# State-space phase: scan write-back moved from the Vector engine to GpSimd, and staging of the transposed matrices moved from GpSimd to the Scalar engine

A Trainium2 kernel in raw Bass, reviewed for correctness before it was run.

## The reference

~~~python
import math
import jax
import jax.numpy as jnp
from jax import lax
import numpy as np
D_MODEL = 1024
BATCH = 1
SEQ = 2048
DEPTH = 1
DEC_BATCH = 8
DEC_SEQ = 8
PAST_LEN = 16384
PAGE_SIZE = 128
N_MIXERS = 2
SSM_WIDTH = D_MODEL // 2
SSM_GROUP = 16
SSM_GROUPS = SSM_WIDTH // SSM_GROUP
SSM_STATE = 64
SGU_WIDTH = D_MODEL
SGU_HEADS = 8
SGU_HEAD_DIM = SGU_WIDTH // SGU_HEADS
CHUNK = 128
N_EXPERT_GROUPS = 4
EXPERTS_PER_GROUP = 4
N_EXPERTS = N_EXPERT_GROUPS * EXPERTS_PER_GROUP
TOP_K = 2
D_EXPERT = D_MODEL // 4
EPS = 1e-6
kernel_name = "hybrid_s5_sgu_hmoe_step"
def rmsnorm(x, g):
    xf = x.astype(jnp.float32)
    y = xf * lax.rsqrt(jnp.mean(xf * xf, axis=-1, keepdims=True) + EPS)
    return (y * g.astype(jnp.float32)).astype(x.dtype)
def layernorm(x, g, b):
    xf = x.astype(jnp.float32)
    xc = xf - jnp.mean(xf, axis=-1, keepdims=True)
    y = xc * lax.rsqrt(jnp.mean(xc * xc, axis=-1, keepdims=True) + EPS)
    return (y * g.astype(jnp.float32) + b.astype(jnp.float32)).astype(x.dtype)
def _linear_recurrence_combine(e1, e2):
    a1r, a1i, b1r, b1i = e1
    a2r, a2i, b2r, b2i = e2
    return (a2r * a1r - a2i * a1i,
            a2r * a1i + a2i * a1r,
            a2r * b1r - a2i * b1i + b2r,
            a2r * b1i + a2i * b1r + b2i)
def ssm_mixer(x, s0_re, s0_im, w_in, lam_re, lam_im, log_step, b_re, b_im, c_re, c_im, d, w_out):
    f32 = jnp.float32
    nb, ns, _ = x.shape
    u = (x @ w_in).astype(f32).reshape(nb, ns, SSM_GROUPS, SSM_GROUP)
    lr = lam_re.astype(f32)
    li = lam_im.astype(f32)
    dt = jnp.exp(log_step.astype(f32))[:, None]
    mag = jnp.exp(lr * dt)
    ang = li * dt
    lb_re = mag * jnp.cos(ang)
    lb_im = mag * jnp.sin(ang)
    den = lr * lr + li * li
    nr = lb_re - 1.0
    coef_re = (nr * lr + lb_im * li) / den
    coef_im = (lb_im * lr - nr * li) / den
    br = b_re.astype(f32)
    bi = b_im.astype(f32)
    bb_re = coef_re[..., None] * br - coef_im[..., None] * bi
    bb_im = coef_re[..., None] * bi + coef_im[..., None] * br
    bu_re = jnp.einsum('bsgc,gpc->bsgp', u, bb_re)
    bu_im = jnp.einsum('bsgc,gpc->bsgp', u, bb_im)
    s0r = s0_re.astype(f32)
    s0i = s0_im.astype(f32)
    bu_re = bu_re.at[:, 0].add(lb_re * s0r - lb_im * s0i)
    bu_im = bu_im.at[:, 0].add(lb_re * s0i + lb_im * s0r)
    a_re = jnp.broadcast_to(lb_re, bu_re.shape)
    a_im = jnp.broadcast_to(lb_im, bu_im.shape)
    _, _, st_re, st_im = lax.associative_scan(
        _linear_recurrence_combine, (a_re, a_im, bu_re, bu_im), axis=1)
    y = (jnp.einsum('gcp,bsgp->bsgc', c_re.astype(f32), st_re)
         - jnp.einsum('gcp,bsgp->bsgc', c_im.astype(f32), st_im)
         + d.astype(f32) * u)
    y = jax.nn.gelu(y.reshape(nb, ns, SSM_WIDTH)).astype(x.dtype)
    a = y @ w_out
    out = a[..., :D_MODEL] * jax.nn.sigmoid(a[..., D_MODEL:])
    return out, st_re[:, -1], st_im[:, -1]
def sgu_mixer(x, w_in, norm_g, norm_b, w_s, b_s, w_out, chunk_len):
    nb, ns, _ = x.shape
    h = jax.nn.gelu(x @ w_in)
    u, v = jnp.split(h, 2, axis=-1)
    v = layernorm(v, norm_g, norm_b)
    L = chunk_len
    vc = v.reshape(nb, ns // L, L, SGU_HEADS, SGU_HEAD_DIM)
    mask = jnp.tril(jnp.ones((L, L), dtype=bool))
    wm = jnp.where(mask, w_s[:, :L, :L], jnp.zeros((), w_s.dtype))
    z = jnp.einsum('hts,bnshd->bnthd', wm, vc) + b_s[:, :L].T[None, None, :, :, None]
    z = z.reshape(nb, ns, SGU_WIDTH)
    return (u * z) @ w_out, v
def hier_moe(x, w_rg, w_re, w_gate, w_up, w_down):
    nb, ns, dm = x.shape
    xt = x.reshape(nb * ns, dm)
    nt = xt.shape[0]
    rows = jnp.arange(nt)
    pg = jax.nn.softmax((xt @ w_rg).astype(jnp.float32), axis=-1)
    g_idx = jnp.argmax(pg, axis=-1)
    g_w = pg[rows, g_idx]
    le = (xt @ w_re).astype(jnp.float32).reshape(nt, N_EXPERT_GROUPS, EXPERTS_PER_GROUP)
    pe = jax.nn.softmax(le[rows, g_idx], axis=-1)
    top_w, top_i = lax.top_k(pe, TOP_K)
    top_w = top_w / jnp.sum(top_w, axis=-1, keepdims=True)
    eid = g_idx[:, None] * EXPERTS_PER_GROUP + top_i
    combine = jnp.sum(jax.nn.one_hot(eid, N_EXPERTS, dtype=jnp.float32)
                      * (g_w[:, None] * top_w)[..., None], axis=1)
    h = jax.nn.silu(jnp.einsum('td,edf->tef', xt, w_gate)) * jnp.einsum('td,edf->tef', xt, w_up)
    h = h * combine.astype(h.dtype)[..., None]
    return jnp.einsum('tef,efd->td', h, w_down).reshape(nb, ns, dm)
def _normal(k, shape, scale):
    return scale * jax.random.normal(k, shape, jnp.float32)
def setup_inputs(seed: int = 0) -> dict:
    key = jax.random.key(seed)
    ks = jax.random.split(key, 32)
    f32 = jnp.float32
    n = jnp.arange(SSM_STATE, dtype=f32)
    return {
        "x_prompt": _normal(ks[0], (BATCH, SEQ, D_MODEL), 1.0),
        "x_sample": _normal(ks[1], (DEC_BATCH, DEC_SEQ, D_MODEL), 1.0),
        "state_ssm_re": _normal(ks[2], (DEC_BATCH, SSM_GROUPS, SSM_STATE), 0.1),
        "state_ssm_im": _normal(ks[3], (DEC_BATCH, SSM_GROUPS, SSM_STATE), 0.1),
        "norm_mix": 1.0 + _normal(ks[4], (DEPTH, D_MODEL), 0.05),
        "norm_ffn": 1.0 + _normal(ks[5], (DEPTH, D_MODEL), 0.05),
        "norm_final": 1.0 + _normal(ks[6], (D_MODEL,), 0.05),
        "ssm_w_in": _normal(ks[7], (D_MODEL, SSM_WIDTH), D_MODEL ** -0.5),
        "ssm_lambda_re": -0.5 + _normal(ks[8], (SSM_GROUPS, SSM_STATE), 0.01),
        "ssm_lambda_im": math.pi * n[None, :] + _normal(ks[9], (SSM_GROUPS, SSM_STATE), 0.01),
        "ssm_log_step": jax.random.uniform(ks[10], (SSM_GROUPS,), f32, math.log(1e-3), math.log(1e-1)),
        "ssm_b_re": _normal(ks[11], (SSM_GROUPS, SSM_STATE, SSM_GROUP), (2 * SSM_GROUP) ** -0.5),
        "ssm_b_im": _normal(ks[12], (SSM_GROUPS, SSM_STATE, SSM_GROUP), (2 * SSM_GROUP) ** -0.5),
        "ssm_c_re": _normal(ks[13], (SSM_GROUPS, SSM_GROUP, SSM_STATE), (2 * SSM_STATE) ** -0.5),
        "ssm_c_im": _normal(ks[14], (SSM_GROUPS, SSM_GROUP, SSM_STATE), (2 * SSM_STATE) ** -0.5),
        "ssm_d": 1.0 + _normal(ks[15], (SSM_GROUPS, SSM_GROUP), 0.1),
        "ssm_w_out": _normal(ks[16], (SSM_WIDTH, 2 * D_MODEL), SSM_WIDTH ** -0.5),
        "sgu_w_in": _normal(ks[17], (D_MODEL, 2 * SGU_WIDTH), D_MODEL ** -0.5),
        "sgu_norm_g": 1.0 + _normal(ks[18], (SGU_WIDTH,), 0.05),
        "sgu_norm_b": _normal(ks[19], (SGU_WIDTH,), 0.02),
        "sgu_w_s": _normal(ks[20], (SGU_HEADS, CHUNK, CHUNK), CHUNK ** -0.5),
        "sgu_b_s": 1.0 + _normal(ks[21], (SGU_HEADS, CHUNK), 0.1),
        "sgu_w_out": _normal(ks[22], (SGU_WIDTH, D_MODEL), SGU_WIDTH ** -0.5),
        "moe_router_group": _normal(ks[23], (DEPTH, D_MODEL, N_EXPERT_GROUPS), D_MODEL ** -0.5),
        "moe_router_expert": _normal(ks[24], (DEPTH, D_MODEL, N_EXPERTS), D_MODEL ** -0.5),
        "moe_w_gate": _normal(ks[25], (DEPTH, N_EXPERTS, D_MODEL, D_EXPERT), D_MODEL ** -0.5),
        "moe_w_up": _normal(ks[26], (DEPTH, N_EXPERTS, D_MODEL, D_EXPERT), D_MODEL ** -0.5),
        "moe_w_down": _normal(ks[27], (DEPTH, N_EXPERTS, D_EXPERT, D_MODEL), D_EXPERT ** -0.5),
    }
def reference(x_prompt, x_sample, state_ssm_re, state_ssm_im, norm_mix, norm_ffn, norm_final,
              ssm_w_in, ssm_lambda_re, ssm_lambda_im, ssm_log_step, ssm_b_re, ssm_b_im,
              ssm_c_re, ssm_c_im, ssm_d, ssm_w_out,
              sgu_w_in, sgu_norm_g, sgu_norm_b, sgu_w_s, sgu_b_s, sgu_w_out,
              moe_router_group, moe_router_expert, moe_w_gate, moe_w_up, moe_w_down):
    xp = x_prompt
    xs = x_sample
    ssm_re_prompt = ssm_im_prompt = ssm_re_sample = ssm_im_sample = sgu_v_sample = None
    for i in range(DEPTH):
        hp = rmsnorm(xp, norm_mix[i])
        hs = rmsnorm(xs, norm_mix[i])
        if i % N_MIXERS == 0:
            zero_state = jnp.zeros((xp.shape[0], SSM_GROUPS, SSM_STATE), jnp.float32)
            mp, ssm_re_prompt, ssm_im_prompt = ssm_mixer(
                hp, zero_state, zero_state, ssm_w_in, ssm_lambda_re, ssm_lambda_im, ssm_log_step,
                ssm_b_re, ssm_b_im, ssm_c_re, ssm_c_im, ssm_d, ssm_w_out)
            ms, ssm_re_sample, ssm_im_sample = ssm_mixer(
                hs, state_ssm_re, state_ssm_im, ssm_w_in, ssm_lambda_re, ssm_lambda_im, ssm_log_step,
                ssm_b_re, ssm_b_im, ssm_c_re, ssm_c_im, ssm_d, ssm_w_out)
        else:
            mp, _ = sgu_mixer(hp, sgu_w_in, sgu_norm_g, sgu_norm_b, sgu_w_s, sgu_b_s, sgu_w_out, CHUNK)
            ms, sgu_v_sample = sgu_mixer(hs, sgu_w_in, sgu_norm_g, sgu_norm_b, sgu_w_s, sgu_b_s,
                                         sgu_w_out, DEC_SEQ)
        xp = xp + mp
        xs = xs + ms
        xp = xp + hier_moe(rmsnorm(xp, norm_ffn[i]), moe_router_group[i], moe_router_expert[i],
                           moe_w_gate[i], moe_w_up[i], moe_w_down[i])
        xs = xs + hier_moe(rmsnorm(xs, norm_ffn[i]), moe_router_group[i], moe_router_expert[i],
                           moe_w_gate[i], moe_w_up[i], moe_w_down[i])
    y_prompt = rmsnorm(xp, norm_final)
    y_sample = rmsnorm(xs, norm_final)
    return (y_prompt, y_sample, ssm_re_prompt, ssm_im_prompt, ssm_re_sample, ssm_im_sample, sgu_v_sample)
_drawn_inputs = setup_inputs
def setup_inputs(seed=0):
    import zlib
    import numpy as np
    out = dict(_drawn_inputs(seed))
    spreads = {}
    factors = {}
    for name, (base, spread) in spreads.items():
        noise = np.random.default_rng([zlib.crc32(name.encode()), seed]).standard_normal(out[name].shape)
        drawn = base * np.exp(spread * noise) if base else spread * noise
        out[name] = jnp.asarray(drawn.astype(out[name].dtype))
    for name, factor in factors.items():
        out[name] = (out[name] * factor).astype(out[name].dtype)
    return out
~~~

## The kernel before

This version passed the check below.

Parts that the change does not touch are left out, as marked.

~~~python
from contextlib import ExitStack
import concourse.bass as bass
from concourse import mybir
F32 = mybir.dt.float32
I32 = mybir.dt.int32
U32 = mybir.dt.uint32
F32R = mybir.dt.float32r
ALU = mybir.AluOpType
ACT = mybir.ActivationFunctionType
AX = mybir.AxisListType.X
ds = bass.ds
P = 128
D = 1024
SEQ, DECB, DECS = 2048, 8, 8
L = 8
NCH = DECB + SEQ // L
NP_CH = SEQ // L
NT = NCH * L
KD = D // P
W = 512
G, GC, ST = 32, 16, 64
PR = G // 2
CB = W // P
TT = -(-NT // P)
TF = NT // P
LAST = NT - TF * P
NG, NEG, NE = 4, 4, 16
DE = 256
SLOTS = (2 * NT + NE * (P - 1)) // P
EPS = 1e-6
INV_2PI = 0.15915494309189535
ROUND = 12582912.0
PI_HI, PI_MID, PI_LO = 6.28125, 0.0019350051879882812, 3.0199159819e-07
PI_IN = 3.1415925
RSQRT_SEED = 1597463007.0
EW = KD * 2 * DE + (DE // P) * D
CUTS, UP_CUTS = 3, 2
CW = EW // CUTS
FULL = 2 * NT // P
C_EXP, C_AT, C_NEXT, C_USED = (i * SLOTS for i in range(4))
SKIP = 1
NF = 4
def hybrid_kernel(nc, x_rows, x_cols, s0, par, b_in, c_in, d_in, gmix, gffn, gfin, w_in, w_out, w_route,
                  w_gu, w_dn, y_out, st_out):
    uD = nc.dram_tensor("u_by_step", (L, P, CB, NCH), F32, kind="Internal").ap()
    yD = nc.dram_tensor("y_by_block", (CB, P, 8, NCH), F32, kind="Internal").ap()
    x2D = nc.dram_tensor("x_sums", (NT + P, D), F32, kind="Internal").ap()
    xnD = nc.dram_tensor("x_normed", (NT, D), F32, kind="Internal").ap()
    outer = ExitStack()
    with outer:
        scope = [outer]
        def sb(name, shape, dt=F32):
            return scope[0].enter_context(nc.sbuf_tensor(name, shape, dt))
        def sem(name):
            return outer.enter_context(nc.semaphore(name))
        def cut(ap, n):
            return ap[0:n]
        pbig = outer.enter_context(nc.psum_tensor("pbig", [P, 8, 512], F32))
# ... lines 59 to 72 left out
        U = sb("U", [P, G, NCH])
        FO = sb("FO", [P, 2, PR, DECB + 1])
        mix = ExitStack()
        scope[0] = mix
        PAR = sb("PAR", [P, 3, PR])
        s0_sb = sb("s0_sb", [P, 2, PR, DECB])
        BC = sb("BC", [P, 4, PR, GC])
# ... lines 80 to 82 left out
        PW = sb("PW", [P, 3, L + 1, PR])
        PH = sb("PH", [P, 2, 8, PR])
        tq = sb("tq", [P, 2, PR * 4])
        BB = sb("BB", [P, 2, PR, GC])
        WT = sb("WT", [P, 2, PR, NP_CH])
        E = sb("E", [P, 2, PR, L * GC])
        CL = sb("CL", [P, 2, PR, (L + 1) * GC])
        T = sb("T", [P, G, L * GC])
# ... lines 91 to 96 left out
        AN = uT[1][:, :, :].rearrange("p b k -> p (b k)")[:, 0:5 * 9 * PR].rearrange("p (f l r) -> p f l r", f=5, l=9)
# ... lines 98 to 109 left out
        ES = [sb(f"ES{b}", [P, 2, P]) for b in range(2)]
        NS = [sb(f"NS{b}", [P, 2, P]) for b in range(2)]
        TS = [sb(f"TS{b}", [P, 2, P]) for b in range(2)]
        MZ = [sb(f"MZ{b}", [P, 2, 2, P]) for b in range(2)]
# ... lines 114 to 137 left out
        WR = sb("WR", [P, 2 * EW])
        WH = sb("WH", [P, 2 * EW], F32R)
        WL = sb("WL", [P, 2 * EW], F32R)
# ... lines 141 to 147 left out
        EE = sb("EE", [P, TT, NG, NEG])
# ... lines 149 to 189 left out
        names = """par_in win_in con_in c_g1 c_pool dch w_scaled act_small pws_ready pool_chain cl_ready tabs_ready
            x_in0 x_in1 sq_done red_done ss_done var_done std_done um_done u_evac u_stored u_in
            k_done k_evac t_in t_zero tr_done mz_done v_done v_used es_done cp_done z_done scan_done turned_on sp_done k_full y_done gelu_done fo_done
            y_stored y_in dchb mz_zero st_stored
            wout_in w2_hi w2_lo ys_done ys_hi ys_lo a_done sig_done x2_done xn_done xr_in0 xr_in1 x2_st0 x2_st1 xn_st0 xn_st1 xt_done xt_evac rl_done rl_evac ssq_done dchc
            dchd dche exp_d cnt_done one_hot_done tbl_done ctl_done d_iota d_ready exp_in
            gat0 gat1 xgt_done xgt_evac xgt_lo gu_done h_done sl_done ht_done ht_evac hi_split lo_split dn_done dn_evac wts
acc_done spare_set f_in0 f_in1 f_in2 f_in3 f_sq f_out f_st0 f_st1 f_st2 f_st3 dchf f_std""".split()
        S = {n: sem(n) for n in names}
        block = outer.enter_context(nc.Block())
        def steps(eng, n, step):
            step(0, 0)
            step(1, 1)
            with eng.Fori(1, n // 2) as i:
                step(2 * i, 0)
                step(2 * i + 1, 1)
# ... lines 206 to 217 left out
        def _(sp):
# ... lines 219 to 248 left out
            for cb in range(CB):
                sp.wait_ge(S["gelu_done"], 8 * (cb + 1))
                sp.dma_start(yD[cb], U[:, cb * 8:(cb + 1) * 8, :]).then_inc(S["y_stored"], 16)
                if cb == CB - 1:
                    sp.wait_ge(S["fo_done"], 2 * PR)
                    sp.wait_ge(S["y_done"], G)
                sp.wait_ge(S["y_stored"], 16 * (cb + 1))
                for g in range(8):
                    sp.dma_start(U[g * GC:(g + 1) * GC, cb * 8:(cb + 1) * 8, :],
                                 yD[cb].rearrange("(i c) g k -> g c i k", c=GC)[g]).then_inc(S["y_in"], 16)
            sp.dma_start(st_out, FO[:, :, :, :]).then_inc(S["st_stored"], 16)
            def c_load(t, b, rows=P):
                if not early(t):
# ... lines 262 to 274 left out
            c_load(3, 1)
            with sp.Fori(1, TF // 2 - 1) as i:
                c_store(2 * i, 0)
                c_load(2 * i + 2, 0)
# ... lines 279 to 300 left out
            for b in range(NF):
                f_load(b, b)
            with sp.Fori(0, TF // NF - 1) as i:
                for b in range(NF):
                    f_store(NF * i + b, b)
# ... lines 306 to 314 left out
        def _(pool):
# ... lines 316 to 326 left out
            def cmul(ore, oim, are, aim, bre, bim, ta, tb):
                ch(pool.tensor_tensor(ta, are, bre, ALU.mult))
                ch(pool.tensor_tensor(ore, aim, bim, ALU.mult))
                ch(pool.tensor_tensor(ore, ta, ore, ALU.subtract))
                ch(pool.tensor_tensor(ta, are, bim, ALU.mult))
                ch(pool.tensor_tensor(oim, aim, bre, ALU.mult))
# ... lines 333 to 340 left out
            for h in (slice(0, hp), slice(hp, PR)):
# ... lines 342 to 349 left out
                ch(pool.tensor_tensor(lim, cim, wre, ALU.mult))
                ch(pool.tensor_tensor(lim, ta, lim, ALU.subtract))
            pool.memset(p1[:, 0:1], 0.0).then_inc(S["cl_ready"], 1)
            pool.wait_ge(S["cl_ready"], 1)
# ... lines 354 to 357 left out
                tj = p1[:, 0:PR * GC].rearrange("p (r c) -> p r c", c=GC)
                cmul(E[:, 0, :, j * GC:(j + 1) * GC], E[:, 1, :, j * GC:(j + 1) * GC], bre, bim, pre, pim, tj, None)
            ch(pool.memset(WT[:, 0, :, 0:1], 1.0))
            ch(pool.memset(WT[:, 1, :, 0:1], 0.0))
            for l in range(8):
                n = 1 << l
                for h in ((slice(0, PR),) if n < NP_CH // 2 else (slice(0, hp), slice(hp, PR))):
                    m = h.stop - h.start
                    pre = PH[:, 0, l, h].unsqueeze(2).to_broadcast([P, m, n])
                    pim = PH[:, 1, l, h].unsqueeze(2).to_broadcast([P, m, n])
                    tl = p1[:, 0:m * n].rearrange("p (r k) -> p r k", k=n)
                    cmul(WT[:, 0, h, n:2 * n], WT[:, 1, h, n:2 * n], WT[:, 0, h, 0:n], WT[:, 1, h, 0:n], pre, pim, tl, None)
            pre = PW[:, 0, L, :].unsqueeze(2).to_broadcast([P, PR, DECB])
            pim = PW[:, 1, L, :].unsqueeze(2).to_broadcast([P, PR, DECB])
            cmul(F0[:, 0, :, :], F0[:, 1, :, :], s0_sb[:, 0, :, :], s0_sb[:, 1, :, :], pre, pim,
                 p1[:, 0:PR * DECB].rearrange("p (r k) -> p r k", k=DECB), None)
            pool.memset(p1[:, 0:1], 0.0).then_inc(S["tabs_ready"], 1)
            pool.wait_ge(S["um_done"], CB * L)
            pool.wait_ge(S["u_evac"], CB * L)
            pool.wait_ge(S["u_stored"], 16 * L)
            pool.wait_ge(S["t_in"], 16 * L * 4)
            for b in range(2):
                pool.memset(MZ[b][:, :, :, :], 0.0).then_inc(S["mz_zero"], 1)
                pool.memset(Sp[b][:, :, DECB:DECB + 1], 0.0).then_inc(S["mz_zero"], 1)
            def b_copy_e(r, b):
                if not early(r):
                    pool.wait_ge(S["tr_done"], r - 1)
                pool.tensor_copy(ES[b][:, :, :], E[:, :, ds(r, 1), :].rearrange("p a o k -> p a (o k)")).then_inc(S["es_done"], 1)
            def b_copy(r, b):
                if not early(r):
                    pool.wait_ge(S["y_done"], 2 * r - 2)
                pool.tensor_copy(NS[b][:, :, :], CL[:, :, ds(r, 1), GC:(L + 1) * GC].rearrange("p a o k -> p a (o k)")).then_inc(S["cp_done"], 1)
                pool.tensor_copy(TS[b][:, :, :], T[:, ds(2 * r, 2), :]).then_inc(S["cp_done"], 1)
                pool.tensor_copy(Sp[b][:, :, 0:DECB], s0_sb[:, :, ds(r, 1), :].rearrange("p a o k -> p a (o k)")).then_inc(S["cp_done"], 1)
            b_copy_e(0, 0)
            b_copy_e(1, 1)
            for r in range(2):
                b_copy_e(r + 2, r)
                b_copy(r, r)
            with pool.Fori(1, PR // 2 - 1) as i:
                for b in range(2):
                    b_copy_e(2 * i + (b + 2), b)
                    b_copy(2 * i + b, b)
            for b in range(2):
                b_copy(PR - 2 + b, b)
            pool.wait_ge(S["y_in"], 16 * CB * 8)
            yflat = U[:, :, :].rearrange("p (b i) k -> p b (i k)", b=CB)
            def c_copy(t, b, rows=P):
                if not early(t):
                    pool.wait_ge(S["ys_lo"], t - 1)
                pool.tensor_copy(ys[b][:, :, 0:rows], yflat[:, :, ds(t * P, rows)]).then_inc(S["ys_done"], 1)
            steps(pool, TF, c_copy)
            c_copy(TF, 0, LAST)
            pool.wait_ge(S["rl_evac"], TT)
            pool.wait_ge(S["st_stored"], 16)
            pool.wait_ge(S["xn_done"], TT)
            for b in range(2):
                pool.wait_ge(S[f"xn_st{b}"], 16 * (TF // 2 + 1 - b))
                pool.wait_ge(S[f"x2_st{b}"], 16 * (TF // 2 + 1 - b))
            pool.iota(iot[:, :], [[1, P]], base=0, channel_multiplier=0, allow_small_or_imprecise_dtypes=True).then_inc(S["d_iota"], 1)
            pool.iota(tokid[:, :], [[P, TT]], base=1, channel_multiplier=1, allow_small_or_imprecise_dtypes=True).then_inc(S["d_iota"], 1)
            pool.iota(spare[:, :], [[0, 1]], base=NT + 1, channel_multiplier=1, allow_small_or_imprecise_dtypes=True).then_inc(S["d_iota"], 1)
            pool.iota(desc[:, :], [[-1, 4]], base=4, channel_multiplier=0, allow_small_or_imprecise_dtypes=True).then_inc(S["d_iota"], 1)
            for c in range(CUTS):
                pool.wait_ge(S["hi_split"], c + 1)
                w = slice(c * CW, (c + 1) * CW)
                pool.tensor_tensor(WL[:, w], WR[:, w], WH[:, w].bitcast(F32), ALU.subtract).then_inc(S["lo_split"], 1)
            pool.wait_ge(S["ctl_done"], 1)
            def gather(t):
# ... lines 427 to 449 left out
        def _(act):
# ... lines 451 to 454 left out
            act.activation(sm[:, 4, :], sm[:, 1, :], ACT.Exp, scale=float(L)).then_inc(S["act_small"], 1)
            act.wait_ge(S["c_g1"], 1)
            act.activation(AN[:, 3, :, :], AN[:, 1, :, :], ACT.Sin).then_inc(S["act_small"], 1)
            act.activation(AN[:, 4, :, :], AN[:, 2, :, :], ACT.Sin).then_inc(S["act_small"], 1)
            def a_step(j, b):
                i = j // 2 if isinstance(j, int) else None
                act.wait_ge(S[f"x_in{b}"], 8 * (j - b) + 16)
                if not (isinstance(j, int) and j == 0):
                    act.wait_ge(S["red_done"], j)
                act.activation(sq[:, :, :], xT[b][:, :, :], ACT.Square).then_inc(S["sq_done"], 1)
                act.wait_ge(S["var_done"], j + 1)
                act.activation(rst[b][:, :], rst[b][:, :], ACT.Sqrt).then_inc(S["std_done"], 1)
            def k_out(n):
                act.wait_ge(S["k_done"], n + 1)
                if n >= 2:
                    act.wait_ge(S["t_in"], 16 * L * (n - 1))
                for h in range(2):
                    act.activation(Kp[n % 2][:, :, :].rearrange("c (r h) k -> c r h k", h=2)[:, :, h, :],
                                   pbig[0:GC, 6 + h, :].rearrange("p (g k) -> p g k", g=4), ACT.Copy).then_inc(S["k_evac"], 1)
            for j in range(L):
                a_step(j, j % 2)
                if j >= L - 4:
                    k_out(j - (L - 4))
            act.wait_ge(S["mz_zero"], 4)
            def b_mz(r, b):
                act.wait_ge(S["tr_done"], r + 1)
                if not early(r):
                    act.wait_ge(S["v_done"], r - 1)
                tr = pbig[:, 4, 0:2 * P].rearrange("p (a m) -> p a m", a=2)
                act.activation(MZ[b][:, 0, :, 0:ST], tr[:, :, 0:ST], ACT.Copy).then_inc(S["mz_done"], 1)
                act.activation(MZ[b][:, 1, :, ST:P], tr[:, :, ST:P], ACT.Copy).then_inc(S["mz_done"], 1)
            def b_gelu(r):
                for g in range(2):
                    act.wait_ge(S["y_done"], 2 * r + g + 1)
                    act.activation(U[:, ds(2 * r + g, 1), :].rearrange("p o k -> p (o k)"), pbig[:, 5 + g, 0:NCH],
                                   ACT.Gelu_apprx_tanh).then_inc(S["gelu_done"], 1)
            b_mz(0, 0)
            b_mz(1, 1)
            for r in range(2):
                b_mz(2 + r, r)
            for r in range(2):
                b_gelu(r)
            with act.Fori(1, PR // 2 - 1) as i:
                for b in range(2):
                    b_mz(2 * i + (b + 2), b)
                for b in range(2):
                    b_gelu(2 * i + b)
            b_gelu(PR - 2)
            b_gelu(PR - 1)
            act.wait_ge(S["wout_in"], 16)
            act.wait_ge(S["gelu_done"], G)
            act.wait_ge(S["fo_done"], 2 * PR)
            for n in (2, 3, 0, 1):
                c = slice(n * 512, (n + 1) * 512)
                act.activation(w2H[:, :, c], w2[:, :, c], ACT.Copy).then_inc(S["w2_hi"], 1)
            def c_y_hi(t, b, rows=P):
                act.wait_ge(S["ys_done"], t + 1)
                if not early(t):
                    act.wait_ge(S["a_done"], 4 * t - 4)
                act.activation(ysH[b][:, :, 0:rows], ys[b][:, :, 0:rows], ACT.Copy).then_inc(S["ys_hi"], 1)
            def c_gate(t, b, rows=P):
                if not early(t, 1):
                    act.wait_ge(S["x2_done"], t)
                for n in range(2):
                    act.wait_ge(S["a_done"], 4 * t + 3 + n)
                    act.activation(sg[0:rows, n * 512:(n + 1) * 512], pbig[0:rows, 2 + n, :], ACT.Sigmoid).then_inc(S["sig_done"], 1)
                act.wait_ge(S["x2_done"], t + 1)
                act.activation(junk[0:rows, :], x2[b][0:rows, :], ACT.Square, accum_out=ssq[0:rows, ds(t, 1)]).then_inc(S["ssq_done"], 1)
            def c_turned(t, rows=P):
                for n in range(2):
                    act.wait_ge(S["xt_done"], 2 * t + n + 1)
                    if n == 0 and not early(t, 1):
                        act.wait_ge(S["rl_done"], t)
                    act.activation(xnT[:, 4 * n:4 * n + 4, 0:rows],
                                   pbig[:, 4 + n, :].rearrange("p (a m) -> p a m", a=4)[:, :, 0:rows], ACT.Copy).then_inc(S["xt_evac"], 1)
            def c_routed(t, rows=P):
                act.wait_ge(S["rl_done"], t + 1)
                act.activation(logit[0:rows, ds(t, 1), :].rearrange("p o k -> p (o k)"), pbig[0:rows, 6, 0:20], ACT.Copy).then_inc(S["rl_evac"], 1)
            c_y_hi(0, 0)
            c_y_hi(1, 1)
# ... lines 535 to 537 left out
            c_turned(0)
            with act.Fori(1, TF // 2 - 1) as i:
                c_y_hi(2 * i + 1, 1)
                c_gate(2 * i, 0)
# ... lines 542 to 566 left out
            for c in range(CUTS):
                act.activation(WH[:, c * CW:(c + 1) * CW], WR[:, c * CW:(c + 1) * CW], ACT.Copy).then_inc(S["hi_split"], 1)
            act.wait_ge(S["ctl_done"], 1)
            def e_x(s, b):
                if not early(s):
                    act.wait_ge(S["gu_done"], s - 1)
                for n in range(2):
                    act.wait_ge(S["xgt_done"], 2 * s + n + 1)
                    act.activation(xgH[b][:, 4 * n:4 * n + 4, :], pbig[:, 4 + n, :].rearrange("p (a m) -> p a m", a=4), ACT.Copy).then_inc(S["xgt_evac"], 1)
            def e_silu(s, b):
                act.wait_ge(S["gu_done"], s + 1)
                if not early(s, 1):
                    act.wait_ge(S["h_done"], s)
                act.activation(sl[:, :], pbig[:, 6, 0:DE], ACT.Silu).then_inc(S["sl_done"], 1)
            def e_y(s, b, maybe=False):
                if maybe:
                    with act.If(used(act, s)):
# ... lines 584 to 590 left out
            def e_y_out(s, b):
# ... lines 592 to 594 left out
                act.wait_ge(S["ctl_done"], 1)
                act.activation(yo[b][:, :].rearrange("p (a m) -> p a m", a=2), pbig[:, 0:2, :], ACT.Copy,
                               scale=cw_of[:, ds(s, 1)]).then_inc(S["dn_evac"], 1)
            def e_word(s):
                return act.value_load(ctrl[0:1, ds(C_NEXT + s, 1)], min_val=0, max_val=EW)
            def e_split(s, to, part):
                with act.If(to != SKIP):
# ... lines 602 to 607 left out
                    for c in (range(UP_CUTS), range(UP_CUTS, CUTS))[part]:
                        act.activation(WH[:, ds(to + c * CW, CW)], WR[:, ds(to + c * CW, CW)], ACT.Copy).then_inc(S["hi_split"], 1)
            def e_act(s, b, to, ahead=True, last=False, maybe=False):
                then = None
                if not last:
# ... lines 613 to 624 left out
            to = e_act(0, 0, e_word(0))
            e_act(1, 1, to, ahead=False)
            def four(i, maybe):
                to = e_word(4 * i + 2)
                for n in range(2, 6):
                    to = e_act(4 * i + n, n % 2, to, ahead=n < 5, maybe=maybe)
            with act.Fori(0, FULL // 4) as i:
                four(i, False)
            with act.Fori(FULL // 4, SLOTS // 4 - 1) as i:
                with act.If(used(act, 4 * i + 1)):
                    four(i, True)
            with act.If(used(act, SLOTS - 3)):
                e_act(SLOTS - 2, 0, e_word(SLOTS - 2), ahead=False, maybe=True)
                e_act(SLOTS - 1, 1, None, last=True, maybe=True)
                e_y(SLOTS - 1, 1, True)
            def f_norm(t, b, rows=P):
                act.wait_ge(S[f"f_in{b}"], 16 * (t // NF) + 16 if isinstance(t, int) else 4 * (t - b) + 16)
# ... lines 642 to 647 left out
            for b in range(NF):
                f_norm(b, b)
            with act.Fori(1, TF // NF) as i:
                for b in range(NF):
                    f_norm(NF * i + b, b)
            f_norm(TF, 0, LAST)
        @block.tensor
        def _(pe):
# ... lines 656 to 668 left out
            for j in range(L):
# ... lines 670 to 673 left out
                for cb in range(CB):
                    if j >= 1:
                        pe.wait_ge(S["u_evac"], CB * (j - 1) + cb + 1)
                    for k in range(KD):
                        mm = pe.matmul(pbig[:, cb, 0:NCH], w1[:, k, cb * P:(cb + 1) * P], xT[b][:, k, :],
                                       start=(k == 0), stop=(k == KD - 1))
                    mm.then_inc(S["um_done"], 1)
                    if cb == 0:
                        pe.wait_ge(S["red_done"], j + 1)
                        pe.matmul(pbig[:, 4 + b, 0:NCH], ones[:, :], red[b][:, :], start=True, stop=True).then_inc(S["ss_done"], 1)
            pe.wait_ge(S["k_evac"], 8)
            pe.wait_ge(S["u_in"], 16 * L * CB)
            def b_state(r, b):
                pe.wait_ge(S["es_done"], r + 1)
                if not early(r, 1):
                    pe.wait_ge(S["mz_done"], 2 * r)
                for a in range(2):
                    mm = pe.transpose(pbig[:, 4, a * P:(a + 1) * P], ES[b][:, a, :], ident[:, :])
                mm.then_inc(S["tr_done"], 1)
                pe.wait_ge(S["mz_done"], 2 * r + 2)
                if not early(r):
# ... lines 695 to 701 left out
            def b_out(r, b):
                pe.wait_ge(S["cp_done"], 3 * r + 3)
                pe.wait_ge(S["sp_done"], 2 * r + 2)
                for g in range(2):
                    if not early(r, 1):
# ... lines 707 to 710 left out
                    pe.matmul(out, NS[b][h:h + ST, 0, :], Sp[b][h:h + ST, 0, 0:NCH], start=False, stop=False)
                    pe.matmul(out, NS[b][h:h + ST, 1, :], Sp[b][h:h + ST, 1, 0:NCH], start=False, stop=True).then_inc(S["y_done"], 1)
            for r in range(4):
                b_state(r, r % 2)
# ... lines 715 to 772 left out
            pe.matmul(pbig[:, 0, 0:TT * NE], upper[:, :], EE[:, :, :, :].rearrange("p t g e -> p (t g e)"), start=True, stop=True)
            pe.matmul(pbig[:, 1, 0:TT * NE], ones[:, :], EE[:, :, :, :].rearrange("p t g e -> p (t g e)"), start=True, stop=True).then_inc(S["cnt_done"], 1)
            for c in range(2):
                pe.wait_ge(S["one_hot_done"], c + 1)
# ... lines 777 to 813 left out
            def e_up_products(s, b, off):
                for k in range(KD):
                    w = ds(off + k * 2 * DE, 2 * DE)
                    pe.matmul(pbig[:, 6, :], xgH[b][:, k, :], WH[:, w], start=(k == 0), stop=False)
                    pe.matmul(pbig[:, 6, :], xgH[b][:, k, :], WL[:, w], start=False, stop=False)
                pe.wait_ge(S["xgt_lo"], 2 * s + 2)
                for k in range(KD):
                    mm = pe.matmul(pbig[:, 6, :], xgL[b][:, k, :], WH[:, ds(off + k * 2 * DE, 2 * DE)], start=False, stop=(k == KD - 1))
                mm.then_inc(S["gu_done"], 1)
            def e_hturn(s, b):
# ... lines 824 to 842 left out
            def e_down_products(s, b, off):
                for n in range(2):
                    for k in range(2):
                        w = ds(off + (KD * 2 * DE + k * D + n * 512), 512)
                        pe.matmul(pbig[:, n, :], hTH[b][:, k, :], WH[:, w], start=(k == 0), stop=False)
                        pe.matmul(pbig[:, n, :], hTH[b][:, k, :], WL[:, w], start=False, stop=False)
                        mm = pe.matmul(pbig[:, n, :], hTL[b][:, k, :], WH[:, w], start=False, stop=(k == 1))
                mm.then_inc(S["dn_done"], 1)
            def words(s):
                return (pe.value_load(ctrl[0:1, ds(C_AT + s, 1)], min_val=0, max_val=EW),
                        pe.value_load(ctrl[0:1, ds(C_EXP + s, 1)], min_val=0, max_val=NE - 1))
            def e_step(s, b, before, last=False, maybe=False, turned=False):
                now = words(s)
                if before and not turned:
# ... lines 857 to 866 left out
            def four(i, maybe):
                now = words(4 * i + 1)
                for n in range(2, 6):
                    now = e_step(4 * i + n, n % 2, now, maybe=maybe, turned=maybe and n == 2)
            with pe.Fori(0, FULL // 4) as i:
                four(i, False)
            e_hturn(FULL // 4 * 4 + 1, 1)
            with pe.Fori(FULL // 4, SLOTS // 4 - 1) as i:
                with pe.If(used(pe, 4 * i + 1)):
                    four(i, True)
                    e_hturn(4 * i + 5, 1)
            with pe.If(used(pe, SLOTS - 3)):
                now = e_step(SLOTS - 2, 0, words(SLOTS - 3), maybe=True, turned=True)
                now = e_step(SLOTS - 1, 1, now, last=True, maybe=True)
                e_hturn(SLOTS - 1, 1)
                e_down(SLOTS - 1, 1, *now, True)
        @block.vector
        def _(dve):
# ... lines 885 to 897 left out
            ch(ts(n_, x_, INV_2PI, ROUND, ALU.mult, ALU.add))
            ch(ts(n_, n_, ROUND, None, ALU.subtract))
            ch(stt(r_, n_, -PI_HI, x_, ALU.mult, ALU.add))
            ch(stt(r_, n_, -PI_MID, r_, ALU.mult, ALU.add))
# ... lines 902 to 913 left out
            def cmul(ore, oim, are, aim, bre, bim, ta, tb):
                ch(tt(ta, are, bre, ALU.mult))
                ch(tt(tb, aim, bim, ALU.mult))
                ch(tt(ore, ta, tb, ALU.subtract))
                ch(tt(ta, are, bim, ALU.mult))
                ch(tt(tb, aim, bre, ALU.mult))
# ... lines 920 to 944 left out
            ch(tt(q1, nr, li, ALU.mult))
            ch(tt(q0, q0, q1, ALU.subtract))
            ch(tt(ci, q0, den, ALU.mult))
            crb, cib = cr.unsqueeze(2).to_broadcast([P, PR, GC]), ci.unsqueeze(2).to_broadcast([P, PR, GC])
# ... lines 949 to 952 left out
            for j in range(L):
# ... lines 954 to 956 left out
                dve.wait_ge(S["ss_done"], j + 1)
                ts(rst[b][:, :], pbig[:, 4 + b, 0:NCH], 1.0 / D, EPS, ALU.mult, ALU.add).then_inc(S["var_done"], 1)
                dve.wait_ge(S["std_done"], j + 1)
                ch(dve.reciprocal(rst[b][:, :], rst[b][:, :]))
                if j >= 2:
                    dve.wait_ge(S["u_stored"], 16 * (j - 1))
                for cb in range(CB):
                    dve.wait_ge(S["um_done"], CB * j + cb + 1)
                    tt(uT[b][:, cb, :], pbig[:, cb, 0:NCH], rst[b][:, :], ALU.mult).then_inc(S["u_evac"], 1)
                if j >= L - 4:
                    n = j - (L - 4)
                    ch(tt(kd[:, :, :], ident[0:GC, 0:GC].unsqueeze(1).to_broadcast([GC, 8, GC]),
                          d_sb[0:GC, n * 8:(n + 1) * 8].unsqueeze(2).to_broadcast([GC, 8, GC]), ALU.mult))
                    dve.wait_ge(S["k_evac"], 2 * n + 2)
                    tt(Kp[n % 2][:, :, 0:GC], Kp[n % 2][:, :, 0:GC], kd[:, :, :], ALU.add).then_inc(S["k_full"], 1)
            dve.wait_ge(S["tabs_ready"], 1)
            dve.wait_ge(S["u_stored"], 16 * L)
            dve.wait_ge(S["um_done"], CB * L)
            dve.wait_ge(S["mz_zero"], 4)
            def b_scans(i, first=False):
                pairs = [(2 * i + b, b) for b in range(2)]
                turn = [[WT[:, a:a + 1, ds(r, 1), :].rearrange("p a o k -> p a (o k)").to_broadcast([P, 2, NP_CH]) for a in range(2)]
                        for r, b in pairs]
                for r, b in pairs:
                    dve.wait_ge(S["v_done"], r + 1)
                    v = pbig[:, 2 * b:2 * b + 2, DECB:NCH]
                    tt(r1[b][:, :, :], v, turn[b][0], ALU.mult).then_inc(S["dchb"], 1)
                    tt(r2[b][:, :, :], v, turn[b][1], ALU.mult).then_inc(S["dchb"], 1)
                for r, b in pairs:
                    dve.wait_ge(S["dchb"], 2 * r + 2)
                    tt(FO[:, :, ds(r, 1), 0:DECB].rearrange("p a o k -> p a (o k)"), pbig[:, 2 * b:2 * b + 2, 0:DECB],
                       F0[:, :, ds(r, 1), :].rearrange("p a o k -> p a (o k)"), ALU.add).then_inc(S["v_used"], 1)
                    tt(z[b][:, 0, :], r1[b][:, 0, :], r2[b][:, 1, :], ALU.add).then_inc(S["z_done"], 1)
                    tt(z[b][:, 1, :], r1[b][:, 1, :], r2[b][:, 0, :], ALU.subtract).then_inc(S["z_done"], 1)
                for r, b in pairs:
                    dve.wait_ge(S["z_done"], 2 * r + 2)
                    mg = mag8[:, ds(r, 1)].to_broadcast([P, NP_CH])
                    for a in range(2):
                        dve.tensor_tensor_scan(r1[b][:, a, :], mg, z[b][:, a, :], 0.0, ALU.mult, ALU.add).then_inc(S["scan_done"], 1)
                for r, b in pairs:
                    dve.wait_ge(S["scan_done"], 2 * r + 2)
                    tt(z[b][:, :, :], r1[b][:, :, :], turn[b][0], ALU.mult).then_inc(S["turned_on"], 1)
                    tt(r2[b][:, :, :], r1[b][:, :, :], turn[b][1], ALU.mult).then_inc(S["turned_on"], 1)
                for r, b in pairs:
                    dve.wait_ge(S["turned_on"], 2 * r + 2)
                    if not first:
                        dve.wait_ge(S["y_done"], 2 * r - 2)
                    tt(Sp[b][:, 0, DECB + 1:NCH + 1], z[b][:, 0, :], r2[b][:, 1, :], ALU.subtract).then_inc(S["sp_done"], 1)
                    tt(Sp[b][:, 1, DECB + 1:NCH + 1], z[b][:, 1, :], r2[b][:, 0, :], ALU.add).then_inc(S["sp_done"], 1)
                for r, b in pairs:
                    dve.wait_ge(S["sp_done"], 2 * r + 2)
                    dve.tensor_copy(FO[:, :, ds(r, 1), DECB:DECB + 1].rearrange("p a o k -> p a (o k)"), Sp[b][:, :, NCH:NCH + 1]).then_inc(S["fo_done"], 2)
            b_scans(0, first=True)
            with dve.Fori(1, PR // 2) as i:
                b_scans(i)
            dve.wait_ge(S["con_in"], 48)
            dve.wait_ge(S["gelu_done"], G)
            for m, n in enumerate((2, 3, 0, 1)):
                c = slice(n * 512, (n + 1) * 512)
                dve.wait_ge(S["w2_hi"], m + 1)
                tt(w2L[:, :, c], w2[:, :, c], w2H[:, :, c].bitcast(F32), ALU.subtract).then_inc(S["w2_lo"], 1)
            def c_y_lo(t, b, rows=P):
                dve.wait_ge(S["ys_hi"], t + 1)
                tt(ysL[b][:, :, 0:rows], ys[b][:, :, 0:rows], ysH[b][:, :, 0:rows].bitcast(F32), ALU.subtract).then_inc(S["ys_lo"], 1)
            NC = 12
            def c_mix(t, b, rows=P):
                at = [0]
                def lk(ins):
                    at[0] += 1
                    ins.then_inc(S["dchc"], 1)
                    dve.wait_ge(S["dchc"], NC * t + at[0])
                dve.wait_ge(S[f"xr_in{b}"], 8 * (t - b) + 16)
                if not early(t):
                    dve.wait_ge(S[f"x2_st{b}"], 8 * (t - b))
                    dve.wait_ge(S[f"xn_st{b}"], 8 * (t - b))
                dve.wait_ge(S["sig_done"], 2 * t + 2)
# ... lines 1033 to 1051 left out
            c_mix(0, 0)
            with dve.Fori(1, TF // 2) as i:
                c_y_lo(2 * i, 0)
                c_mix(2 * i - 1, 1)
# ... lines 1056 to 1075 left out
            first_max(ohg, lg, gm, R3[5][:, :, :])
            dch(tt(R3[0][:, :, :], lg, b4(gm), ALU.subtract))
            dve.nop().then_inc(S["exp_in"], 1)
            for g in range(NG):
# ... lines 1080 to 1085 left out
            first_max(oh2, R3[7][:, :, :], m2, R3[5][:, :, :])
            dch(tt(R1[4][:, :], m2, m1, ALU.subtract))
            dve.nop().then_inc(S["exp_in"], 1)
            dve.wait_ge(S["exp_d"], 2)
# ... lines 1090 to 1106 left out
            dch(dve.tensor_tensor_scan(flat(inc_t), flat(rst_t), flat(cnt), 0.0, ALU.mult, ALU.add))
            dch(tt(exc_t[:, :, :], inc_t[:, :, :], cnt[:, :, :], ALU.subtract))
            ne, nti, ntf, cum, bas = tei[:, 0, :], tei[:, 1, :], te[:, 1, :], te[:, 2, :], te[:, 3, :]
            dch(ts(ne, inc_t[:, :, TT - 1], float(P - 1), None, ALU.add))
# ... lines 1111 to 1114 left out
            beg = te[:, 4, :]
            dch(tt(beg, cum, ntf, ALU.subtract))
            dch(ts(bas, beg, float(P), 1.0, ALU.mult, ALU.add))
            dch(tt(exc_t[:, :, :], exc_t[:, :, :], bas.unsqueeze(2).to_broadcast([P, NE, TT]), ALU.add))
# ... lines 1119 to 1163 left out
            def e_x_lo(s, b):
                for n in range(2):
# ... lines 1166 to 1168 left out
                    tt(xgL[b][:, 4 * n:4 * n + 4, :], pbig[:, 4 + n, :].rearrange("p (a m) -> p a m", a=4),
                       xgH[b][:, 4 * n:4 * n + 4, :].bitcast(F32), ALU.subtract).then_inc(S["xgt_lo"], 1)
            def e_h(s, b):
                dve.wait_ge(S["sl_done"], s + 1)
# ... lines 1173 to 1175 left out
            def e_ht(s, b):
# ... lines 1177 to 1181 left out
                dve.wait_ge(S["dche"], s + 1)
                tt(hTL[b][:, :, :], ht, hTH[b][:, :, :].bitcast(F32), ALU.subtract).then_inc(S["ht_evac"], 1)
            def e_word(s):
                return dve.value_load(ctrl[0:1, ds(C_NEXT + s, 1)], min_val=0, max_val=EW)
            def e_split(s, to, part):
                with dve.If(to != SKIP):
                    e = dve.value_load(ctrl[0:1, ds(C_EXP + s, 1)], min_val=0, max_val=NE - 1)
                    for c in (range(UP_CUTS), range(UP_CUTS, CUTS))[part]:
                        dve.wait_ge(S["hi_split"], e * CUTS + (CUTS + c + 1))
                        dve.wait_ge(S["ctl_done"], 1)
                        w = ds(to + c * CW, CW)
                        tt(WL[:, w], WR[:, w], WH[:, w].bitcast(F32), ALU.subtract).then_inc(S["lo_split"], 1)
            dve.wait_ge(S["lo_split"], CUTS)
            e_x_lo(0, 0)
            def e_step(s, b, to, ahead=True, last=False):
                then = None
                if not last:
# ... lines 1199 to 1235 left out
def kernel(**inputs):
# ... lines 1237 to 1272 left out
    ins = {k: nc.dram_tensor(f"in_{k}", v.shape, mybir.dt.from_np(v.dtype), kind="ExternalInput").ap()
           for k, v in arrays.items()}
    y_out = nc.dram_tensor("out_y", (NT, D), F32, kind="ExternalOutput").ap()
    st_out = nc.dram_tensor("out_st", (P, 2, PR, DECB + 1), F32, kind="ExternalOutput").ap()
# ... lines 1277 to 1286 left out
~~~

## The change

The change rebalances the per-pair loop of the recurrent mixer. The Scalar engine now copies each pair's `E` matrices into `ES` right after it has evacuated the previous transpose in that slot. GpSimd takes over the last stage of the scan: it combines `z` and `r2` into the shifted states `Sp` and stores the final state into `FO`. The Vector engine is left with the two rotations and the scan, and waits on `sp_done` only before it overwrites what GpSimd reads.

~~~diff
--- before.py
+++ after.py
@@ -378,29 +378,29 @@
             pool.wait_ge(S["t_in"], 16 * L * 4)
             for b in range(2):
                 pool.memset(MZ[b][:, :, :, :], 0.0).then_inc(S["mz_zero"], 1)
                 pool.memset(Sp[b][:, :, DECB:DECB + 1], 0.0).then_inc(S["mz_zero"], 1)
-            def b_copy_e(r, b):
-                if not early(r):
-                    pool.wait_ge(S["tr_done"], r - 1)
-                pool.tensor_copy(ES[b][:, :, :], E[:, :, ds(r, 1), :].rearrange("p a o k -> p a (o k)")).then_inc(S["es_done"], 1)
             def b_copy(r, b):
                 if not early(r):
                     pool.wait_ge(S["y_done"], 2 * r - 2)
                 pool.tensor_copy(NS[b][:, :, :], CL[:, :, ds(r, 1), GC:(L + 1) * GC].rearrange("p a o k -> p a (o k)")).then_inc(S["cp_done"], 1)
                 pool.tensor_copy(TS[b][:, :, :], T[:, ds(2 * r, 2), :]).then_inc(S["cp_done"], 1)
                 pool.tensor_copy(Sp[b][:, :, 0:DECB], s0_sb[:, :, ds(r, 1), :].rearrange("p a o k -> p a (o k)")).then_inc(S["cp_done"], 1)
-            b_copy_e(0, 0)
-            b_copy_e(1, 1)
-            for r in range(2):
-                b_copy_e(r + 2, r)
-                b_copy(r, r)
-            with pool.Fori(1, PR // 2 - 1) as i:
+            def b_states(r, b):
+                pool.wait_ge(S["turned_on"], 2 * r + 2)
+                pool.tensor_tensor(Sp[b][:, 0, DECB + 1:NCH + 1], z[b][:, 0, :], r2[b][:, 1, :], ALU.subtract).then_inc(S["sp_done"], 1)
+                pool.tensor_tensor(Sp[b][:, 1, DECB + 1:NCH + 1], z[b][:, 1, :], r2[b][:, 0, :], ALU.add).then_inc(S["sp_done"], 1)
+                pool.wait_ge(S["sp_done"], 2 * r + 2)
+                pool.tensor_copy(FO[:, :, ds(r, 1), DECB:DECB + 1].rearrange("p a o k -> p a (o k)"), Sp[b][:, :, NCH:NCH + 1]).then_inc(S["fo_done"], 2)
+            for b in range(2):
+                b_copy(b, b)
+            for b in range(2):
+                b_states(b, b)
+            with pool.Fori(1, PR // 2) as i:
                 for b in range(2):
-                    b_copy_e(2 * i + (b + 2), b)
                     b_copy(2 * i + b, b)
-            for b in range(2):
-                b_copy(PR - 2 + b, b)
+                for b in range(2):
+                    b_states(2 * i + b, b)
             pool.wait_ge(S["y_in"], 16 * CB * 8)
             yflat = U[:, :, :].rearrange("p (b i) k -> p b (i k)", b=CB)
             def c_copy(t, b, rows=P):
                 if not early(t):
@@ -475,33 +475,39 @@
                 a_step(j, j % 2)
                 if j >= L - 4:
                     k_out(j - (L - 4))
             act.wait_ge(S["mz_zero"], 4)
-            def b_mz(r, b):
+            def b_es(r, b):
+                act.activation(ES[b][:, :, :], E[:, :, ds(r, 1), :].rearrange("p a o k -> p a (o k)"), ACT.Copy).then_inc(S["es_done"], 1)
+            def b_mz(r, b, more=True):
                 act.wait_ge(S["tr_done"], r + 1)
                 if not early(r):
                     act.wait_ge(S["v_done"], r - 1)
                 tr = pbig[:, 4, 0:2 * P].rearrange("p (a m) -> p a m", a=2)
                 act.activation(MZ[b][:, 0, :, 0:ST], tr[:, :, 0:ST], ACT.Copy).then_inc(S["mz_done"], 1)
                 act.activation(MZ[b][:, 1, :, ST:P], tr[:, :, ST:P], ACT.Copy).then_inc(S["mz_done"], 1)
+                if more:
+                    b_es(r + 2, b)
             def b_gelu(r):
                 for g in range(2):
                     act.wait_ge(S["y_done"], 2 * r + g + 1)
                     act.activation(U[:, ds(2 * r + g, 1), :].rearrange("p o k -> p (o k)"), pbig[:, 5 + g, 0:NCH],
                                    ACT.Gelu_apprx_tanh).then_inc(S["gelu_done"], 1)
-            b_mz(0, 0)
-            b_mz(1, 1)
-            for r in range(2):
-                b_mz(2 + r, r)
-            for r in range(2):
-                b_gelu(r)
-            with act.Fori(1, PR // 2 - 1) as i:
+            b_es(0, 0)
+            b_es(1, 1)
+            for r in range(4):
+                b_mz(r, r % 2)
+            b_gelu(0)
+            b_gelu(1)
+            with act.Fori(1, PR // 2 - 2) as i:
                 for b in range(2):
                     b_mz(2 * i + (b + 2), b)
                 for b in range(2):
                     b_gelu(2 * i + b)
-            b_gelu(PR - 2)
-            b_gelu(PR - 1)
+            b_mz(PR - 2, 0, more=False)
+            b_mz(PR - 1, 1, more=False)
+            for r in range(PR - 4, PR):
+                b_gelu(r)
             act.wait_ge(S["wout_in"], 16)
             act.wait_ge(S["gelu_done"], G)
             act.wait_ge(S["fo_done"], 2 * PR)
             for n in (2, 3, 0, 1):
@@ -980,8 +986,10 @@
                 for r, b in pairs:
                     dve.wait_ge(S["v_done"], r + 1)
                     v = pbig[:, 2 * b:2 * b + 2, DECB:NCH]
                     tt(r1[b][:, :, :], v, turn[b][0], ALU.mult).then_inc(S["dchb"], 1)
+                    if not first:
+                        dve.wait_ge(S["sp_done"], 2 * r - 2)
                     tt(r2[b][:, :, :], v, turn[b][1], ALU.mult).then_inc(S["dchb"], 1)
                 for r, b in pairs:
                     dve.wait_ge(S["dchb"], 2 * r + 2)
                     tt(FO[:, :, ds(r, 1), 0:DECB].rearrange("p a o k -> p a (o k)"), pbig[:, 2 * b:2 * b + 2, 0:DECB],
@@ -996,17 +1004,8 @@
                 for r, b in pairs:
                     dve.wait_ge(S["scan_done"], 2 * r + 2)
                     tt(z[b][:, :, :], r1[b][:, :, :], turn[b][0], ALU.mult).then_inc(S["turned_on"], 1)
                     tt(r2[b][:, :, :], r1[b][:, :, :], turn[b][1], ALU.mult).then_inc(S["turned_on"], 1)
-                for r, b in pairs:
-                    dve.wait_ge(S["turned_on"], 2 * r + 2)
-                    if not first:
-                        dve.wait_ge(S["y_done"], 2 * r - 2)
-                    tt(Sp[b][:, 0, DECB + 1:NCH + 1], z[b][:, 0, :], r2[b][:, 1, :], ALU.subtract).then_inc(S["sp_done"], 1)
-                    tt(Sp[b][:, 1, DECB + 1:NCH + 1], z[b][:, 1, :], r2[b][:, 0, :], ALU.add).then_inc(S["sp_done"], 1)
-                for r, b in pairs:
-                    dve.wait_ge(S["sp_done"], 2 * r + 2)
-                    dve.tensor_copy(FO[:, :, ds(r, 1), DECB:DECB + 1].rearrange("p a o k -> p a (o k)"), Sp[b][:, :, NCH:NCH + 1]).then_inc(S["fo_done"], 2)
             b_scans(0, first=True)
             with dve.Fori(1, PR // 2) as i:
                 b_scans(i)
             dve.wait_ge(S["con_in"], 48)
~~~

## The check

The check is the build for the chip, then a run in the instruction-level simulator with its race detector on. The run must end, and the outputs must be finite and agree with the reference within bounds. The ways it can end:

A. it passes
B. a data race: two accesses to the same memory (SBUF, PSUM or DRAM) that nothing orders, a PSUM bank conflict among them
C. a semaphore race: a wait that different increments can meet, or an increment or clear that is not ordered with a wait and can change what the wait sees
D. deadlock or hang: instructions wait on each other for ever, whether the build finds the cycle, the simulator stops, or the run times out
E. NaN or inf turns up in an output or on the way
F. wrong values: finite, but they differ from the reference by more than the check allows
G. a read of memory that was never written or still holds another tile's data, or an access out of bounds
H. the build refuses the kernel: no space, an operand or instruction that the hardware rules do not allow, or a check of the builder such as low-precision accumulation
I. the chip stops the program with an error

## The review, before the run

Constants: PR = 16, G = 32, NCH = 264, DECB = 8, and `Fori` excludes its upper bound.

**ES on ACT.**
- The first `b_es` follows `act.wait_ge(S["mz_zero"], 4)`. GpSimd issues those memsets after its phase-A waits and after its chained writes of `E`, so reading `E` is ordered.
- `b_es(r + 2, b)` follows `act.wait_ge(S["tr_done"], r + 1)`, so PE has finished with that slot.
- Trips: es 0 and 1, then 2..5 from `range(4)`, then 6..15 from i = 1..5. That is 16 increments, and PE needs at most 16.
- `b_mz` runs 0..15 and `b_gelu` runs 0..15, in the same interleaving as before. Safe.

**Sp on GpSimd.**
- `b_copy(r, b)` waits for `y_done` ≥ 2r−2, which means `b_out(r-2)` is complete. It stands before `b_states(r, b)`, so the removed DVE wait is covered.
- Columns 0:8, 8 and 9:265 are disjoint.
- PE still waits for `cp_done` 3r+3 and `sp_done` 2r+2.
- The `FO` copy waits for `sp_done` 2r+2 on its own engine.
- The copy's read of column 264 precedes the write two pairs later, with a wait on a later GpSimd instruction between them.

**z and r2 across engines.**
- GpSimd reads them after `turned_on` ≥ 2r+2.
- DVE overwrites `r2[b]` after `dve.wait_ge(S["sp_done"], 2 * r - 2)`, so both GpSimd reads for r−2 are done.
- `z[b]` is overwritten later still, behind `dchb`. Safe.

**FO and end of phase.**
- `fo_done` totals 16 × 2 = 32, as SP and ACT expect.
- The last one follows `turned_on` = 32, so it also covers DVE's work before the memory is reused.
- DVE writes FO columns 0:8 and GpSimd writes column 8, with no common bytes.

**Deadlock.**
- GpSimd's `b_copy(2i+1)` needs `b_out(2i-1)`, which needs `b_states(2i-1)`, issued earlier.
- DVE trip i needs only the GpSimd states of trip i−1.
- PE's state steps need ACT's copies and `v_used`, neither of which waits on a later state. No cycle found in the shown code.

**Operands and numerics.** GpSimd touches only SBUF here. ACT copies fp32 with `ACT.Copy`, as elsewhere. The arithmetic is the same. No uninitialised column is read.

**r1 on DVE, the place that deserves the least trust.**
- At the end of a trip, `tt(z[b][:, :, :], r1[b]...)` and `tt(r2[b][:, :, :], r1[b]...)` read `r1[b]`.
- The old code then made DVE wait for `turned_on` 2r+2. That wait was there for the sums, but it also retired these readers before the next trip.
- The wait has moved to GpSimd. The next trip opens with a wait on `v_done`, then `tt(r1[b][:, :, :], v, turn[b][0], ALU.mult)`. The new `sp_done` wait comes only after that write.
- Trip 1, r = 2: `v_done` ≥ 3 comes from PE's four leading `b_state` calls, which need `v_used` but not `turned_on`. No wait covers the trip-0 readers of `r1[0]`.
- r = 3: DVE has by then waited for `sp_done` ≥ 2, which covers pair 0 only. The readers of `r1[1]` belong to pair 1.
- Later trips show the same gap, since `v_done` does not depend on the preceding pair's `turned_on`.

This is write-after-read on one in-order engine, and the values would probably come out right. The kernel otherwise puts a semaphore between dependent instructions of one engine. It even does so for the write-after-write on `p1`, with `pool.wait_ge(S["cl_ready"], 1)`. The Trainium skill's VectorE page says the drain does not stand in for a semaphore on a same-engine read-after-write. If the detector also asks for a completion edge on write-after-read, it reports `r1`. If it accepts program order there, everything else closes. Moving the `sp_done` wait above the `r1` write would remove the doubt.

Chances: A 41%, B 50%, C 2%, D 3%, E 0.5%, F 1%, G 1%, H 1%, I 0.5%.

Forecast: B

## The result

The version failed with a data race.

~~~text
RaceCondition: Single-core race (core 0)
WRITE(r10) without proper synchronization with prior op READ(r10) which is DVE instruction #153, but this WRITE is only synchronized with DVE instructions through #151.
Prior Instruction I-7416 : DVE TensorTensor out=[dt.float32@r20_set:[[512, 128], [1, 512]]] in=[dt.float32@r10_set:[[512, 128], [1, 512]], dt.float32@WT_set+4096:[[8192, 128], [0, 2], [1, 256]]] op=AluOpType.mult  update:S[turned_on]++1
Current Instruction I-7430 : DVE TensorTensor out=[dt.float32@r10_set:[[512, 128], [1, 512]]] in=[dt.float32@pbig_set+8:[[4096, 128], [512, 2], [1, 256]], dt.float32@WT_set:R[DVE_tmp_7435][[8192, 128], [0, 2], [1, 256]]] op=AluOpType.mult  update:S[dchb]++1
~~~

## The repair

A later version passed the same check. Against the failing version:

~~~diff
--- before.py
+++ after.py
@@ -980,18 +980,20 @@
             dve.wait_ge(S["um_done"], CB * L)
             dve.wait_ge(S["mz_zero"], 4)
             def b_scans(i, first=False):
                 pairs = [(2 * i + b, b) for b in range(2)]
                 turn = [[WT[:, a:a + 1, ds(r, 1), :].rearrange("p a o k -> p a (o k)").to_broadcast([P, 2, NP_CH]) for a in range(2)]
                         for r, b in pairs]
                 for r, b in pairs:
                     dve.wait_ge(S["v_done"], r + 1)
                     v = pbig[:, 2 * b:2 * b + 2, DECB:NCH]
+                    if not first:
+                        dve.wait_ge(S["turned_on"], 2 * r - 2)
                     tt(r1[b][:, :, :], v, turn[b][0], ALU.mult).then_inc(S["dchb"], 1)
                     if not first:
                         dve.wait_ge(S["sp_done"], 2 * r - 2)
                     tt(r2[b][:, :, :], v, turn[b][1], ALU.mult).then_inc(S["dchb"], 1)
                 for r, b in pairs:
                     dve.wait_ge(S["dchb"], 2 * r + 2)
                     tt(FO[:, :, ds(r, 1), 0:DECB].rearrange("p a o k -> p a (o k)"), pbig[:, 2 * b:2 * b + 2, 0:DECB],
                        F0[:, :, ds(r, 1), :].rearrange("p a o k -> p a (o k)"), ALU.add).then_inc(S["v_used"], 1)
                     tt(z[b][:, 0, :], r1[b][:, 0, :], r2[b][:, 1, :], ALU.add).then_inc(S["z_done"], 1)
~~~

## Why

**The fault.** In `b_scans`, two instructions at the end of each trip read `r1[b]`:

- `tt(z[b][:, :, :], r1[b][:, :, :], turn[b][0], ALU.mult).then_inc(S["turned_on"], 1)`
- `tt(r2[b][:, :, :], r1[b][:, :, :], turn[b][1], ALU.mult).then_inc(S["turned_on"], 1)`

The next trip on the same buffer opens by overwriting it with `tt(r1[b][:, :, :], v, turn[b][0], ALU.mult).then_inc(S["dchb"], 1)`.

Before the change, Vector then ran `dve.wait_ge(S["turned_on"], 2 * r + 2)` for both pairs. Its purpose in the code was to order the sums into `Sp`. It also made Vector wait until both readers of both `r1` buffers were complete before the next trip. The change took that block to GpSimd, and the wait went with it. Vector's replacement, `dve.wait_ge(S["sp_done"], 2 * r - 2)`, stands after the `r1` write and before the `r2` write. It guards `r2` and the later writes of `z`, but comes one instruction too late for `r1`.

**How the message comes about.**

- The prior instruction reads `r10_set`, writes `r20_set` and takes `WT_set+4096`. A partition of `WT` holds 2 × 16 × 256 = 8192 elements, so offset 4096 is a = 1, r = 0. This is the second reader of `r1[0]` in `b_scans(0, first=True)`.
- The current instruction writes `r10_set` from `pbig_set+8`, with a register-held `WT` offset. It is the first multiplication inside the `Fori`. The next write of that buffer after r = 0 is at i = 1, r = 2.
- On Vector the first call ends: two scans of pair 0, two scans of pair 1, `z[0]`, `r2[0]`, `z[1]`, `r2[1]`. The message gives #153 to the `r2[0]` product, so if waits take no number, #152 is the `z[0]` product and #151 is the last scan of pair 1.
- That agrees with the last same-engine wait before the write, `dve.wait_ge(S["scan_done"], 2 * r + 2)` with r = 1, which asks for 4. The only wait after it is `v_done` ≥ 3, and by the message it adds nothing past #151.

The same argument leaves `r1[1]` open at r = 3, since `sp_done` ≥ 2 covers pair 0 only. The run stopped at the first report, so this second place is not run.

**The repair.** It adds, ahead of the `r1` write, `if not first:` and `dve.wait_ge(S["turned_on"], 2 * r - 2)`. Each pair makes two increments, so pair r−2 makes the last of its own at count 2r−2. For r = 2 the wait asks for 2, and for r = 3 it asks for 4. Both readers of the buffer are then complete before it is overwritten. This is a real completion edge and does not merely hide the report. The wait cannot block for ever, because its increments belong to Vector instructions issued in the previous trip.

The repair touches nothing else, and that version passed. The move of `ES` to the Scalar engine has no part in the reported race. Nor are `b_states` on GpSimd and the `FO` copy there at fault in themselves; moving that block carried the wait away.

**Not settled.** Raising the existing `sp_done` wait above the `r1` write should also order it, since GpSimd raises `sp_done` only after waiting on `turned_on`. It would make Vector wait for GpSimd earlier than needed (not run). Which lines #151 and #152 stand for is inferred from the code order.

## On a chip

Harm on a chip is not shown and looks unlikely: the order is write-after-read on one in-order engine, and two other Vector products are issued between the last reader of each `r1` buffer and its overwrite. The Trainium skill's page "VectorE: DVE Perf Modes" measured stale data only for a same-engine read-after-write with no wait, and reports that one intervening Vector instruction removed it. It gives no measurement for a write-after-read between two instructions, so this rests on that page and the code order, not on a run.

## The review in hindsight

The review was right and named the exact buffer, trip and missing edge. The deciding step was to ask what else the removed `turned_on` wait had covered: "That wait was there for the sums, but it also retired these readers before the next trip." It then placed the new wait against the write: "The new `sp_done` wait comes only after that write." The worked case r = 2 is the one in the tool's message.

What it left open was whether the detector demands a completion edge for write-after-read on one engine, hence 50% against 41%. Its supporting example was a write-after-write on `p1`, which is not the same hazard. The printed code does not state the detector's rule, so some doubt was fair.

Its suggested cure, moving the `sp_done` wait up, differs from the repair that was run.

## What to carry to other kernels

When a block moves to another engine, list every hazard that its waits closed on the old engine, including those of buffers the block never names. Here a wait that stood before the sums into `Sp` also retired the readers of `r1`. For each buffer rewritten at the top of a loop, find the wait that covers its last readers in the previous trip, and check that it stands before the write and not one instruction after it. This race detector reported a write-after-read between two Vector instructions as a race, so program order alone did not pass here.
